# A change to a kernel

A Trainium2 kernel in raw Bass. Each change is traced through the code before it is run; then its result is given, and at the end why.

## The inputs

From the reference program:

~~~python
D_MODEL = 1024
BATCH = 1
SEQ = 256
DEPTH = 2
GRID_W = 64
CTX_LEN = 256
N_MIXERS = 3
Q_BLOCK = 128
ROPE_THETA = 10000.0
NORM_EPS = 1e-6
N_MOD = 6
MLA_HEADS = 8
MLA_Q_LORA = 512
MLA_KV_LORA = 256
MLA_NOPE = 128
MLA_ROPE = 64
MLA_V = 128
CONV_WIDTH = 3
CONV_DIM = D_MODEL
GQA_HEADS = 16
GQA_KV_HEADS = 8
GQA_HEAD_DIM = 128
MOE_GROUPS = 4
MOE_EXPERTS_PER_GROUP = 8
MOE_EXPERTS = MOE_GROUPS * MOE_EXPERTS_PER_GROUP
MOE_TOP_K = 2
MOE_FF = 512
MOE_BLOCK = 128
HEAD_DIM = 64
ATTN_Q_HEADS = D_MODEL // (2 * HEAD_DIM)
ATTN_KV_HEADS = max(1, ATTN_Q_HEADS // 4)
RET_HEADS = D_MODEL // (2 * HEAD_DIM)
ATTN_WIDTH = ATTN_Q_HEADS * HEAD_DIM
KV_WIDTH = ATTN_KV_HEADS * HEAD_DIM
RET_WIDTH = RET_HEADS * HEAD_DIM
MIX_WIDTH = ATTN_WIDTH + RET_WIDTH
IN_WIDTH = ATTN_WIDTH + 2 * KV_WIDTH + 4 * RET_WIDTH
WINDOW = 128
ATTN_BLOCK = 128
RET_CHUNK = 128
RET_THETA = 10000.0
D_FF = ((8 * D_MODEL // 3 + 127) // 128) * 128
LN_EPS = 1e-5
GN_EPS = 1e-6
def setup_inputs(seed=0):
    out = dict(first_inputs(seed))
    for name, value in second_inputs(seed + 1).items():
        if name != "x":
            out[name + "_2"] = value
    return out
def setup_inputs(seed=0):
    import zlib
    import numpy as np
    out = dict(_drawn_inputs(seed))
    spreads = {}
    factors = {'mla_g_q': 8.0,
     'mla_g_kv': 6.688,
     'moe_b_group': 12.473,
     'attn_sinks_2': 37.618,
     'norm_ffn_g': 3.768,
     'moe_b_expert': 6.032}
    for name, (base, spread) in spreads.items():
        noise = np.random.default_rng([zlib.crc32(name.encode()), seed]).standard_normal(out[name].shape)
        drawn = base * np.exp(spread * noise) if base else spread * noise
        out[name] = __import__('jax').numpy.asarray(drawn.astype(out[name].dtype))
    for name, factor in factors.items():
        out[name] = (out[name] * factor).astype(out[name].dtype)
    return out
~~~

## The kernel

This version passes the check below. Parts that the changes do not touch are left out, as marked.

~~~python
from contextlib import ExitStack
import concourse.bass as bass
import numpy as np
from concourse import mybir
F32 = mybir.dt.float32
F32R = mybir.dt.float32r
I32 = mybir.dt.int32
ACT = mybir.ActivationFunctionType
ALU = mybir.AluOpType
X = mybir.AxisListType.X
P = 128
D = 1024
KD = D // P
TL = 256
TA = 512
# ... lines 16 to 18 left out
NOPE, ROPE, DV = 128, 64, 128
QW = NOPE + ROPE
MLA_SCALE = float(QW) ** -0.5
GRID_W = 64
GROUPS, PER_GROUP = 4, 8
EXPERTS = GROUPS * PER_GROUP
FF = 512
FT = FF // P
CAP = P // 2
OUT_OF_BOUNDS = 4096.0
# ... lines 29 to 31 left out
HD = 64
# ... lines 33 to 36 left out
RING = 6
# ... lines 38 to 45 left out
def blocks_of(tokens):
    return EXPERTS + 2 * tokens // (CAP + 1) + 2
def shape_constants():
# ... lines 49 to 51 left out
    before = np.triu(np.ones((P, P), f), 1)
    iota = np.tile(np.arange(P, dtype=f), (P, 1))
    lane = np.arange(P)[:, None] + P * np.arange(4)[None, :]
    place = np.concatenate([2 * lane + 1, 2 * lane + 2, lane + 1], axis=1).astype(f)
    half = (np.arange(P)[:, None] // CAP - 2).astype(f)
    base = np.concatenate([ident, ones, before, iota, place, half], axis=1)
    def angles(pos, half, theta):
        freq = theta ** (-np.arange(half, dtype=f) / f(half))
        return (pos.astype(f)[:, None] * freq[None, :].astype(f)).astype(f)
    rows, cols = np.repeat(np.arange(TL // GRID_W), GRID_W), np.tile(np.arange(GRID_W), TL // GRID_W)
    quarter = ROPE // 4
    ang = np.concatenate([angles(p, quarter, f(10000.0)).T for p in (rows, rows, cols, cols)], axis=0)
# ... lines 64 to 69 left out
    mla = np.concatenate([cos, sin, turn], axis=1)
    pos = np.arange(TL, dtype=f)
    half = HD // 2
    inv = (f(10000.0) ** (-np.arange(0, HD, 2, dtype=f) / f(HD))).astype(f)
    a = (pos[:, None] * inv[None, :]).astype(f).T
    a = np.concatenate([a, a, a, a], axis=0)
    inv = (f(1.0) / (f(10000.0) ** np.linspace(0.0, 1.0, half, dtype=f))).astype(f)
    r = (pos[:, None] * inv[None, :]).astype(f).T
    r = np.repeat(r, 2, axis=0)
    r = np.concatenate([r, r], axis=0)
    turn_a, turn_r = np.zeros((P, P), f), np.zeros((P, P), f)
    for b in range(0, P, HD):
        for i in range(half):
            turn_a[b + half + i, b + i] = -1.0
            turn_a[b + i, b + half + i] = 1.0
# ... lines 85 to 90 left out
    mask = np.concatenate([own, prev, own], axis=1)
# ... lines 92 to 94 left out
    mix = np.concatenate([np.cos(a), np.sin(a), np.cos(r), np.sin(r), turn_a, turn_r, head_mean, mask,
                          ones / f(D)] + decay, axis=1).astype(f)
# ... lines 97 to 109 left out
    def __init__(self, sem, base=0, per_turn=0):
        self.sem, self.base, self.n, self.per_turn = sem, base, base, per_turn
class Lane:
    def __init__(self, eng, line, spare):
        self.eng, self.line, self.spare, self.turn, self.last = eng, line, spare, None, None
    def wait(self, signal, value):
        value += signal.base
        if self.turn is not None and signal.per_turn:
            value = self.turn * signal.per_turn + value
        self.eng.wait_ge(signal.sem, value)
    def inc(self, ins, signal=None):
        signal = signal or self.line
        ins.then_inc(signal.sem, 1)
        signal.n += 1
        self.last = (signal, signal.n - signal.base)
    def join(self):
        self.wait(*self.last)
    def settle(self):
        self.eng.sem_inc(self.spare.sem, 1)
def program(nc, xT, vec, base_c, mla_c, mix_c, w, out):
    ctx = ExitStack()
    with ctx:
# ... lines 132 to 138 left out
        def sig(name, per_turn=0):
            return Signal(ctx.enter_context(nc.semaphore(name)), 0, per_turn)
        reused = {}
        def shared(name, count, turns=0):
            if name not in reused:
                reused[name] = [ctx.enter_context(nc.semaphore(name)), 0]
            sem, base = reused[name]
            reused[name][1] += count
            return Signal(sem, base, count * turns)
        ring_at = used_bytes[0]
        ring = sb("ring", [P, RING, SLOT])
        XT = sb("XT", [P, KD, TA])
# ... lines 151 to 153 left out
        BASE = sb("BASE", [P, 4 * P + 13])
        RS = sb("RS", [P, 2, TA])
        MOD = [sb(f"MOD{l}", [P, 48, 2]) for l in range(2)]
# ... lines 157 to 160 left out
        ps = ctx.enter_context(nc.psum_tensor("ps", [P, 8, 512], F32))
        IDENT, ONES, BEFORE, IOTA = (BASE[:, i * P:(i + 1) * P] for i in range(4))
        PLACE = BASE[:, 4 * P:4 * P + 12].rearrange("p (c t) -> p c t", c=3)
        HALF_ROW = BASE[:, 4 * P + 12:4 * P + 13]
        def vcol(name, width, shift=0):
            return VECS[:, VEC[name] + shift:VEC[name] + shift + width]
        def carver():
            used = [0]
            def take(width):
                at = used[0]
                used[0] += width
                assert used[0] <= ARENA_W, (used[0], ARENA_W)
                return arena[:, at:at + width]
# ... lines 174 to 180 stand in the diff
        mix_in = sig("mix_in")
        stages_done = sig("stages_done")
        slot_in = [sig(f"slot_in{i}") for i in range(RING)]
        spare = sig("spare")
        line = {e: sig(f"line_{e}") for e in ("pe", "act", "dve", "pool")}
        loop_line = {"act": sig("loop_line_act", ACT_PER_LAYER), "dve": sig("loop_line_dve", DVE_PER_LAYER)}
        loads, frees, arrivals, place_of, before = [], [], [], [], []
# ... lines 188 to 211 left out
        def slot_ready(L, n, later=0):
# ... lines 213 to 224 left out
        def end(L, name):
            if L.last:
                L.join()
            L.eng.sem_inc(stages_done.sem, 1)
# ... lines 229 to 234 left out
        class Opening:
            SLOTS = 4
            def __init__(self):
                self.cond = sig("mod_cond")
                self.rows = sig("mod_rows")
# ... lines 240 to 252 left out
                for s in range(self.SLOTS):
                    plan(columns(w["w_mod"][0], 512 * s, 512 * (s + 1)), (KD, 512), (self.rows, s + 1), s)
            def weights(self, s):
                return slot(self.first + s).rearrange("p (k n) -> p k n", k=KD)
            def pe(self, L):
# ... lines 258 to 271 left out
                for s in range(self.SLOTS):
# ... lines 273 to 280 left out
                    L.inc(mm, self.rows)
# ... lines 282 to 285 left out
            def act(self, L):
# ... lines 287 to 291 left out
                for k in range(0, KD, 2):
                    L.inc(act.activation(A[:, k, :], XT[:, k, :], ACT.Square), self.sq_act)
                def keep_rows(s):
                    L.eng.wait_ge(self.rows.sem, s + 1)
# ... lines 296 to 303 left out
                for k in range(KD):
                    L.eng.wait_ge(self.scaled.sem, k + 1)
                    a = A[:, k, 0:TL]
                    L.inc(act.activation(a, a, ACT.Identity, bias=MOD[0][:, k, 0:1], scale=GAIN[0][:, 0, k, 0:1]), self.done_lat)
                end(L, "act")
            def dve(self, L):
# ... lines 310 to 313 left out
                for k in range(1, KD, 2):
                    L.inc(v.tensor_tensor(A[:, k, :], XT[:, k, :], XT[:, k, :], ALU.mult), self.sq_dve)
# ... lines 316 to 318 left out
                L.inc(v.tensor_scalar(RS[:, 0, :], ps[:, 6, :], 1.0 / D, NORM_EPS, ALU.mult, ALU.add), self.var)
                L.eng.wait_ge(self.std.sem, 1)
                L.inc(v.reciprocal(RS[:, 0, :], RS[:, 0, :]))
                L.join()
                for k in range(KD):
                    L.inc(v.tensor_tensor(A[:, k, :], XT[:, k, :], RS[:, 0, :], ALU.mult), self.scaled)
                L.eng.wait_ge(self.turned.sem, self.SLOTS)
                add_bias(L, 0, ps[:, 0, 0:32], 0, 16)
                L.join()
                L.inc(make_gain(L, 0, 0), self.gains)
                L.join()
                for k in range(KD):
                    a = A[:, k, TL:TA]
                    L.inc(v.tensor_scalar(a, a, GAIN[0][:, 0, k, 1:2], MOD[0][:, k, 1:2], ALU.mult, ALU.add), self.done_ctx)
                end(L, "dve")
        def add_bias(L, l, rows, c0, c1):
            b = vcol("b_mod", 48, 48 * l)
            L.inc(L.eng.tensor_tensor(MOD[l][:, c0:c1, :], rows.rearrange("p (c a) -> p c a", a=2),
                                      b[:, c0:c1].unsqueeze(2).to_broadcast([P, c1 - c0, 2]), ALU.add))
        def make_gain(L, l, which):
            g = vcol("norm_ffn" if which else "norm_mix", KD, KD * l).unsqueeze(2).to_broadcast([P, KD, 2])
            at = KD * (3 * which + 1)
            return L.eng.scalar_tensor_tensor(out=GAIN[l][:, which], in0=MOD[l][:, at:at + KD, :], scalar=1.0, in1=g,
                                              op0=ALU.add, op1=ALU.mult)
        class LaterMods:
# ... lines 344 to 354 left out
            def plan(self, count):
                for _ in range(count):
# ... lines 357 to 361 left out
            def step(self, L, name, n):
                j, k = n // KD, n % KD
                i = (self.POOL_SLOTS if name == "pool" else self.DVE_SLOTS)[j]
                wk = slot(self.slots[i]).rearrange("p (k n) -> p k n", k=KD)[:, k, :]
                acc = ACC[name][j % 2]
                if k == 0:
                    slot_ready(L, self.slots[i])
                    if j >= 2:
                        L.eng.wait_ge(self.turned[name].sem, j - 1)
                    ins = L.eng.tensor_scalar(acc, wk, CONDS[:, 0:1], None, ALU.mult)
                else:
                    L.eng.wait_ge(self.summed[name].sem, n)
                    if name == "dve":
                        ins = L.eng.scalar_tensor_tensor(out=acc, in0=wk, scalar=CONDS[:, k:k + 1], in1=acc, op0=ALU.mult, op1=ALU.add)
                    else:
                        L.inc(L.eng.tensor_scalar(PROD, wk, CONDS[:, k:k + 1], None, ALU.mult))
                        L.join()
                        ins = L.eng.tensor_tensor(acc, acc, PROD, ALU.add)
                L.inc(ins, self.summed[name])
# ... lines 381 to 406 left out
        class Norm:
# ... lines 408 to 425 left out
            def act(self, L):
# ... lines 427 to 429 left out
                T = self.T
# ... lines 431 to 459 left out
            def dve(self, L):
# ... lines 461 to 463 left out
                T = self.T
# ... lines 465 to 558 left out
        take = carver()
# ... lines 560 to 570 left out
        PROD = take(TA)
        CONDS = take(KD)
        SMALL = take(16)
        PL = [arena[:, 8 * TA + 4 * D + i * 2 * TA:8 * TA + 4 * D + (i + 1) * 2 * TA].rearrange("p (j n) -> p j n", j=2) for i in range(2)]
# ... lines 575 to 580 left out
        class Mla:
            PAIRS, UNITS_Q = 4, 8
# ... lines 583 to 621 left out
            def pe(self, L):
# ... lines 623 to 696 left out
                def scores(u):
                    p, q = u // 2, u % 2
                    rows = slice(q * P, (q + 1) * P)
# ... lines 700 to 704 left out
                    for j in range(2):
                        half = slice(j * ROPE, (j + 1) * ROPE)
# ... lines 707 to 726 left out
                def output_tile(m, heads):
# ... lines 728 to 731 left out
                    bank = (7, 0, 1, 2, 3, 4, 5, 7)[m]
# ... lines 733 to 752 left out
                for u in range(self.UNITS_Q):
# ... lines 754 to 756 left out
                    if u % 2 == 0:
                        if p + 1 < self.PAIRS:
                            queries(p + 1)
                        else:
                            L.eng.wait_ge(self.q_ready.sem, self.PAIRS)
# ... lines 762 to 767 left out
                    if u % 2 == 0 and p + 1 < self.PAIRS:
# ... lines 769 to 771 left out
                    if u % 2 == 0 and p + 1 < self.PAIRS:
# ... lines 773 to 790 left out
            def act(self, L):
# ... lines 792 to 826 left out
                for u in range(self.UNITS_Q):
# ... lines 828 to 832 left out
                    if q == 0 and p + 1 < self.PAIRS:
# ... lines 834 to 839 left out
                    if q == 0 and p + 1 < self.PAIRS:
# ... lines 841 to 845 left out
            def dve(self, L):
# ... lines 847 to 849 left out
                def normalise_latents(i):
# ... lines 851 to 860 left out
                    L.join()
# ... lines 862 to 865 left out
                def rotate_keys():
                    r = slice(0, ROPE)
# ... lines 868 to 870 left out
                    L.join()
                    for j in range(2):
                        L.inc(dve.tensor_tensor(KPE[j * ROPE:(j + 1) * ROPE, 0:TL], T1[r], QR[r], ALU.add), self.latents)
                    L.join()
                def rotate(p):
# ... lines 876 to 880 left out
                    L.join()
                    L.inc(dve.tensor_tensor(QR, QR, T1, ALU.add), self.q_ready)
                    L.join()
                def largest(u):
# ... lines 885 to 887 left out
                    L.join()
                    L.inc(dve.tensor_scalar(NEG[q], MAXS[q], -MLA_SCALE, None, ALU.mult), self.neg)
                def normalise(u):
# ... lines 891 to 893 left out
                    L.join()
# ... lines 895 to 904 left out
                done = 30
                for u in range(self.UNITS_Q):
                    later.steps(L, done, done + 2)
# ... lines 908 to 912 left out
                    later.steps(L, done + 2, done + 6)
                    done += 6
                L.eng.wait_ge(self.outs_copied.sem, self.UNITS_Q)
                add_bias(L, 0, ps[:, 6, TL:TL + 64], 16, 48)
                L.join()
                L.inc(make_gain(L, 0, 1), self.rows_read)
                total = KD * len(later.DVE_SLOTS)
                for m in range(KD):
                    L.eng.wait_ge(self.y_tiles.sem, m + 1)
                    xs = XT[:, m, 0:TL]
                    L.inc(dve.scalar_tensor_tensor(out=xs, in0=ps[:, (7, 0, 1, 2, 3, 4, 5, 7)[m], 0:TL],
                                                   scalar=MOD[0][:, 2 * KD + m, 0:1], in1=xs, op0=ALU.mult, op1=ALU.add), self.y_added)
                    last = min(done + 5, total)
                    later.steps(L, done, last)
                    done = last
                later.steps(L, done, total)
# ... lines 929 to 931 left out
                L.join()
# ... lines 933 to 935 left out
        def gated_tile(L, l, which, tokens, ready, value, bank, m):
            L.wait(ready, value)
            for c in range(tokens // TL):
                xs = XT[:, m, c * TL:(c + 1) * TL]
                L.inc(L.eng.scalar_tensor_tensor(out=xs, in0=ps[:, bank, c * TL:(c + 1) * TL],
                                                 scalar=MOD[l][:, 3 * KD * which + 2 * KD + m, c:c + 1], in1=xs,
                                                 op0=ALU.mult, op1=ALU.add))
        class Moe:
            def __init__(self, l, tokens, norm):
                self.l, self.T, self.NT, self.norm = l, tokens, tokens // P, norm
                self.NB = blocks_of(tokens)
                NT = self.NT
# ... lines 948 to 957 left out
                self.counts = shared("moe_counts", 1)
                self.counts_kept = shared("moe_counts_kept", 1)
                self.firsts = shared("moe_firsts", 1)
# ... lines 961 to 972 stand in the diff
                self.gated = sig(f"moe{l}_gated")
                self.multiplied = sig(f"moe{l}_multiplied")
                self.hidden_turned = sig(f"moe{l}_hidden_turned")
# ... lines 976 to 989 stand in the diff
                NT, NB = self.NT, self.NB
                take = carver()
# ... lines 992 to 998 stand in the diff
                self.GP, self.GB, self.CG, self.OG = (tiles(GROUPS) for _ in range(4))
                self.GW, self.GS = tiles(1), tiles(1)
                self.TMP = tiles(EXPERTS)
                self.EL, self.EB, self.ES, self.CE = (tiles(PER_GROUP) for _ in range(4))
                self.OE = [tiles(PER_GROUP) for _ in range(2)]
                self.WT = [tiles(1) for _ in range(2)]
                self.WS = tiles(1)
                self.O32 = [tiles(EXPERTS) for _ in range(2)]
                self.BOTH = tiles(EXPERTS)
                self.RANK = [tiles(1) for _ in range(2)]
                self.QUOT = [tiles(1) for _ in range(2)]
                self.BLK = [tiles(1) for _ in range(2)]
                self.CNT, self.NBLK = take(P), take(P)
                self.FIRST = take(EXPERTS + 1)
# ... lines 1013 to 1026 stand in the diff
                return weight.rearrange("(j p c) n -> p j (c n)", j=2, p=P)
            def weights(self, a, which):
                wv = slot(self.first + 3 * a + which)
                if which == 2:
                    return wv.rearrange("p (c n) -> p c n", c=FT)
                return wv.rearrange("p (j c n) -> p j c n", j=2, c=4)
            def arrived(self, eng, pair, a, which):
# ... lines 1034 to 1041 stand in the diff
                for k in range(KD):
                    L.wait(self.norm.done, (k + 1) * self.T // TL)
                    mm = pe.matmul(ps[0:36, 7, 0:self.T], router[:, k, :], A[:, k, 0:self.T], start=k == 0, stop=k == KD - 1)
                L.inc(mm, self.logits_made)
                L.wait(self.logits_copied, 1)
                for t in range(NT):
                    mm = pe.transpose(ps[:, 0, 36 * t:36 * t + 36], self.SUM[0:36, t * P:(t + 1) * P], IDENT[0:36, 0:36])
                L.inc(mm, self.logits)
                for t in range(NT):
                    if t >= 2:
                        L.wait(self.rows_kept, t - 1)
                    for k in range(KD):
                        mm = pe.transpose(ps[:, 1 + 2 * (t % 2) + k // 4, k % 4 * P:(k % 4 + 1) * P],
                                          A[:, k, t * P:(t + 1) * P], IDENT)
# ... lines 1056 to 1062 left out
                for t in range(NT):
                    mm = pe.matmul(ps[0:EXPERTS, 6, 0:P], self.BOTH[:, t, :], ONES, start=t == 0, stop=t == NT - 1)
                L.inc(mm, self.counts)
                L.wait(self.counts_kept, 1)
                L.inc(pe.matmul(ps[:, 0, 0:EXPERTS + 1], self.NBLK[0:EXPERTS, :], BEFORE[0:EXPERTS, 0:EXPERTS + 1],
                                start=True, stop=True), self.firsts)
                for t in range(NT):
                    for c in range(2):
                        L.wait(self.places, 2 * t + c + 1)
                        mm = pe.matmul(ps[:, 6, 0:2 * NB], self.AT_PLACE[t][c],
                                       self.AT_BLOCK[t][c].rearrange("p c b -> p (c b)"),
                                       start=t + c == 0, stop=2 * t + c == 2 * NT - 1)
# ... lines 1075 to 1085 stand in the diff
                    for a in range(2):
                        gate, up, down = (self.weights(a, i) for i in range(3))
                        for which in range(2):
                            self.arrived(pe, pair, a, which)
                        lo, hi = self.range_of(pe, pair, a)
                        with pe.Fori(lo, hi) as b:
                            pe.wait_ge(self.x_kept.sem, b + 1)
                            pe.sem_inc(spare.sem, 1)
                            for k in range(KD):
                                c, j = k // 2, k % 2
                                x = self.XB[:, c, j * CAP:(j + 1) * CAP]
                                pe.matmul(ps[0:CAP, 0, :], x, gate[:, j, c, :], start=k == 0, stop=k == KD - 1)
                                mm = pe.matmul(ps[CAP:P, 0, :], x, up[:, j, c, :], start=k == 0, stop=k == KD - 1)
                            mm.then_inc(self.hidden.sem, 1)
# ... lines 1100 to 1126 stand in the diff
                             for i in range(2))
            def count_of(self, eng):
                return eng.value_load(self.FIRSTI[0:1, EXPERTS:EXPERTS + 1], min_val=EXPERTS, max_val=self.NB - 2)
            def act(self, L):
                act, NT = L.eng, self.NT
                begin(L, "act")
                def store_rows(t):
# ... lines 1134 to 1138 left out
                    L.join()
# ... lines 1140 to 1148 left out
                L.wait(self.table_kept, 1)
# ... lines 1150 to 1153 left out
                with act.Fori(0, EXPERTS // 2) as pair:
                    for a in range(2):
                        lo, hi = self.range_of(act, pair, a)
                        with act.Fori(lo, hi) as b:
                            act.wait_ge(self.hidden.sem, b + 1)
# ... lines 1159 to 1175 stand in the diff
                begin(L, "dve")
                def lanes(ap, n):
                    return ap.to_broadcast([P, NT, n])
                def row(ap, n):
                    return ap.unsqueeze(1).to_broadcast([P, NT, n])
                def step(ins, signal=None):
                    L.inc(ins, signal)
                    L.join()
                def first_of_largest(values, n, cand, one_hot):
                    step(v.tensor_reduce(self.M1[:, :, 0], values, X, ALU.max))
                    step(v.tensor_tensor(cand, values, lanes(self.M1, n), ALU.is_ge))
                    step(v.scalar_tensor_tensor(out=cand, in0=cand, scalar=-64.0, in1=row(IOTA[:, 0:n], n),
                                                op0=ALU.mult, op1=ALU.add))
                    step(v.tensor_reduce(self.M1[:, :, 0], cand, X, ALU.min))
                    step(v.tensor_tensor(one_hot, cand, lanes(self.M1, n), ALU.is_equal))
# ... lines 1191 to 1203 left out
                L.inc(v.tensor_copy(self.SUM[0:36, 0:self.T], ps[0:36, 7, 0:self.T]), self.logits_copied)
# ... lines 1205 to 1220 left out
                for c in range(2):
                    first_of_largest(self.EB, PER_GROUP, self.CE, self.OE[c])
                    pick(self.WT[c], self.ES, self.OE[c], PER_GROUP)
# ... lines 1224 to 1227 left out
                step(v.tensor_tensor(self.WS, self.WT[0], self.WT[1], ALU.add))
                step(v.reciprocal(self.WS, self.WS))
                step(v.tensor_tensor(self.WS, self.WS, self.GW, ALU.mult))
                for c in range(2):
                    step(v.tensor_tensor(self.WT[c], self.WT[c], self.WS, ALU.mult))
                L.wait(self.counts, 1)
                step(v.tensor_copy(self.CNT[0:EXPERTS, :], ps[0:EXPERTS, 6, 0:P]))
                step(v.tensor_scalar(self.NBLK[0:EXPERTS, :], self.CNT[0:EXPERTS, :], float(CAP), 1.0, ALU.is_gt, ALU.add))
                for r in range(2, -(-self.T // CAP)):
                    step(v.scalar_tensor_tensor(out=self.NBLK[0:EXPERTS, :], in0=self.CNT[0:EXPERTS, :], scalar=float(r * CAP),
                                                in1=self.NBLK[0:EXPERTS, :], op0=ALU.is_gt, op1=ALU.add))
                v.sem_inc(self.counts_kept.sem, 1)
                L.wait(self.firsts, 1)
                step(v.tensor_copy(self.FIRST, ps[:, 0, 0:EXPERTS + 1]))
                step(v.tensor_copy(self.FIRSTI, self.FIRST))
                for c in range(2):
                    step(v.tensor_tensor(self.TMP, ps[:, 5, 0:32 * NT].rearrange("p (t e) -> p t e", t=NT), self.O32[c], ALU.mult))
                    step(v.tensor_reduce(self.RANK[c][:, :, 0], self.TMP, X, ALU.add))
                    pick(self.BLK[c], row(self.FIRST[:, 0:EXPERTS], EXPERTS), self.O32[c], EXPERTS)
                    step(v.tensor_scalar(self.QUOT[c], self.RANK[c], float(CAP), None, ALU.is_ge))
                    for r in range(2, -(-self.T // CAP)):
                        step(v.scalar_tensor_tensor(out=self.QUOT[c], in0=self.RANK[c], scalar=float(r * CAP), in1=self.QUOT[c],
                                                    op0=ALU.is_ge, op1=ALU.add))
                    step(v.tensor_tensor(self.BLK[c], self.BLK[c], self.QUOT[c], ALU.add))
                    step(v.scalar_tensor_tensor(out=self.RANK[c], in0=self.QUOT[c], scalar=-float(CAP), in1=self.RANK[c],
                                                op0=ALU.mult, op1=ALU.add))
                for t in range(NT):
                    for c in range(2):
                        L.inc(v.tensor_scalar(self.AT_PLACE[t][c].rearrange("p (j a) -> p j a", j=2),
# ... lines 1257 to 1271 stand in the diff
                        with v.Fori(lo, hi) as b:
                            v.wait_ge(self.gated.sem, b + 1)
# ... lines 1274 to 1311 stand in the diff
                                         in_offset=bass.IndirectOffsetOnAxis(ap=self.IDXG, axis=0),
                                         bounds_check=2 * self.T - 1, oob_is_err=False).then_inc(self.gathered.sem, 16)
                gather(slice(0, 1), 1)
                g.wait_ge(self.gathered.sem, 16)
                g.wait_ge(self.block_turned.sem, 1)
                gather(slice(1, 2), 2)
                with g.Fori(0, blocks) as b:
                    g.wait_ge(self.gathered.sem, b * 16 + 32)
# ... lines 1320 to 1337 stand in the diff
        CZ = take(4 * TL).rearrange("p (m t) -> p m t", m=4)
        BZ = take(KD * TL).rearrange("p (m t) -> p m t", m=KD)
        conv_at = arena_at + 4 * (4 * TL + 4 * (TL + 2) + 4 * TL + KD * TL)
# ... lines 1341 to 1344 left out
        class Conv:
            def __init__(self):
# ... lines 1347 to 1354 left out
                pieces = [columns(win, part * D + half * 512, part * D + half * 512 + 512)
                          for half in range(2) for part in (1, 2, 0)]
# ... lines 1357 to 1363 left out
            def round_stream(self, L, k):
                L.wait(norms[2].done, k + 1)
# ... lines 1366 to 1421 left out
            def dve(self, L):
# ... lines 1423 to 1432 left out
                for i in range(4 * KD):
                    part, t = i // 4, i % 4
                    m, kind = 4 * (part // 3) + t, part % 3 if i < self.y_first else None
                    if kind == 1:
# ... lines 1437 to 1439 left out
                    if kind == 2:
# ... lines 1441 to 1446 left out
                    if kind == 1:
                        L.join()
                        L.inc(v.tensor_scalar(CZ[:, t, :], CU[:, t, 0:TL], taps[:, 0, m:m + 1], None, ALU.mult))
                        for j in (1, 2):
                            L.join()
                            L.inc(v.scalar_tensor_tensor(out=CZ[:, t, :], in0=CU[:, t, j:j + TL], scalar=taps[:, j, m:m + 1],
                                                         in1=CZ[:, t, :], op0=ALU.mult, op1=ALU.add))
                        L.join()
                    if kind == 2 and t:
                        split_gated(m - 1)
                    if kind == 2 and t == 3:
                        split_gated(m)
                end(L, "dve")
        take = carver()
# ... lines 1461 to 1463 left out
        QA, QT, KR = (take(4 * TL).rearrange("p (m t) -> p m t", m=4) for _ in range(3))
# ... lines 1465 to 1468 left out
        RAW = [take(TL) for _ in range(2)]
        R1, R2 = take(TL), take(TL)
        SC, PT = (take(2 * 3 * P).rearrange("p (j n) -> p j n", j=2) for _ in range(2))
        RETAINED = [SC, PT]
        MAXES = take(6).rearrange("p (j c) -> p j c", j=2)
        NEG_P, SINK_NEG, SUMS_P, SINK_EXP, DEN_P = (take(4).rearrange("p (j b) -> p j b", j=2) for _ in range(5))
# ... lines 1475 to 1478 left out
        YS = place("YS", [P, KD, 2, TL], F32R, ys_at)
# ... lines 1480 to 1492 left out
        class Ffn:
# ... lines 1494 to 1531 left out
            def round_weights(self, L, u, later=0):
                n, source, _ = self.unit(u)
# ... lines 1534 to 1616 left out
        VALUE_UNIT, GATE_UNIT, Y_UNIT, B_UNIT = 12, 16, 20, 24
        class Mixer:
            ROTATED = ([("ka", 0)] + [("qa", t) for t in range(4)] + [("qr", t) for t in range(4)] + [("kr", t) for t in range(4)])
            VALUE_STEP, GATE_STEP, STEPS = 13, 17, 21
            PAIRS = 4
# ... lines 1622 to 1673 left out
            def unit(self, u):
                if u >= Y_UNIT:
                    j, half = 6 + (u - Y_UNIT) % 4, (u - Y_UNIT) // 4
# ... lines 1677 to 1917 left out
            def act(self, L):
# ... lines 1919 to 1947 left out
                for i in range(self.STEPS):
# ... lines 1949 to 1962 left out
                    if i == 5:
                        L.wait(self.values, 2)
                        L.inc(act.copy(VA, ps[:, 5:7, 0:P]), self.values_kept)
                        act.sem_inc(self.values_kept.sem, 1)
# ... lines 1967 to 2010 left out
            def dve(self, L):
# ... lines 2012 to 2128 left out
                for i in range(4):
                    self.units_used(L, B_UNIT + i + 1)
                    xs = XT[:, 2 * i:2 * i + 2, 0:TL]
# ... lines 2132 to 2168 left out
        block = ctx.enter_context(nc.Block())
        @block.sync
        def _(sp):
            sp.dma_start(VECS[:, :], vec).then_inc(const_in.sem, 16)
            sp.dma_start(BASE[:, :], base_c).then_inc(const_in.sem, 16)
            sp.dma_start(XT[:, :, :], xT).then_inc(x_in.sem, 16)
# ... lines 2175 to 2181 left out
            while n < len(loads):
                moe = next((m for m in moes if m.first == n - RING), None)
# ... lines 2184 to 2187 left out
                sp.wait_ge(moe.table_kept.sem, moe.table_kept.base + 1)
                def blocks_through(e):
                    return sp.value_load(moe.FIRSTI[0:1, bass.ds(e + 1, 1)], min_val=1, max_val=moe.NB - 2)
                with sp.Fori(0, EXPERTS // 2 - 1) as pair:
                    for a in range(2):
                        e = pair * 2 + (2 + a)
                        blocks = blocks_through(pair * 2 + a)
                        for j, name in enumerate(("moe_w_gate", "moe_w_up", "moe_w_down")):
                            freed = moe.hidden if j < 2 else moe.down
                            sp.wait_ge(freed.sem, blocks)
# ... lines 2198 to 2203 left out
                sp.wait_ge(moe.down.sem, blocks_through(EXPERTS - 2))
                sp.sem_inc(spare.sem, 1)
                n += 3 * EXPERTS - RING
            sp.wait_ge(stages_done.sem, 3 * (len(first_stack) + 1 + LAYERS * len(layer)))
            sp.dma_start(out, XT[:, :, 0:TL]).then_inc(const_in.sem, 16)
            sp.wait_ge(const_in.sem, 48)
        @block.gpsimd
        def _(pool):
# ... lines 2212 to 2216 left out
        def _(act):
# ... lines 2218 to 2231 left out
        def _(pe):
            L = Lane(pe, line["pe"], spare)
            pe.sem_inc(ffns[0].w_used.sem, UNITS)
# ... lines 2235 to 2242 left out
        def _(dve):
# ... lines 2244 to 2286 left out
def kernel(**inputs):
# ... lines 2288 to 2291 left out
    def given(name, a):
        arrays[name] = np.ascontiguousarray(a)
        return nc.dram_tensor(name, arrays[name].shape, mybir.dt.from_np(arrays[name].dtype), kind="ExternalInput").ap()
# ... lines 2295 to 2304 left out
~~~

## The check

Each version is built for the chip and then run in the instruction-level simulator with its race detector on. The run must end, and the outputs must be finite and agree with the reference within bounds. A version can fail by a data race, a semaphore race, a deadlock, NaN or inf, wrong values, a read of memory that it has not written, or a refusal by the build. The simulator fills memory that was never written with NaN and refuses most reads of bytes that still belong to an earlier tile. The race detector takes semaphore waits and drains, with what follows from them, as order. Queue order serves between TensorE's matmuls and transposes, except in the row-tile case below; on another engine it does not order a compute instruction's write after an earlier compute instruction's read, whatever the distance. It also counts as data races, when nothing orders them, two engines on one PSUM bank and 32-partition quadrant, reads included; two matmuls from different row tiles of one tiling mode into one bank and quadrant; and two Pool instructions in which different Q7 cores both read or both write the same 16 partitions, the cores being counted from each operand's start partition. A wait on an engine's compute instruction covers its earlier compute instructions. Most reads of SBUF or PSUM bytes last written under another tensor's name are refused, padding included.

## Change 1, to the kernel above

~~~diff
--- before.py
+++ after.py
@@ -174,7 +174,6 @@
             take.used = lambda: used[0]
             return take
         f_rows = nc.dram_tensor("f_rows", [TL, D], F32, kind="Internal").ap()
-        y_rows = nc.dram_tensor("y_rows", [2 * TL, D], F32, kind="Internal").ap()
         const_in = sig("const_in")
         x_in = sig("x_in")
         mla_in = sig("mla_in")
@@ -961,12 +960,9 @@
                 self.places = shared("moe_places", 2 * NT)
                 self.table = shared("moe_table", 1)
                 self.table_kept = shared("moe_table_kept", 1)
-                self.sum_turned = shared("moe_sum_turned", NT)
-                self.sum_made = shared("moe_sum_made", NT)
-                self.sum_added = shared("moe_sum_added", NT)
-                self.scattered_all = shared("moe_scattered_all", 1)
+                self.combined = shared("moe_combined", 2)
+                self.gathered_all = shared("moe_gathered_all", 1)
                 self.rows_out = [shared(f"moe_rows_out{i}", 16 * NT // 2) for i in range(2)]
-                self.pairs_in = [shared(f"moe_pairs_in{i}", 16 * NT // 2) for i in range(2)]
                 self.block_turned = sig(f"moe{l}_block_turned")
                 self.x_kept = sig(f"moe{l}_x_kept")
                 self.hidden = sig(f"moe{l}_hidden")
@@ -976,14 +972,13 @@
                 self.h_kept = sig(f"moe{l}_h_kept")
                 self.down = sig(f"moe{l}_down")
                 self.y_kept = sig(f"moe{l}_y_kept")
-                self.stored = sig(f"moe{l}_stored")
+                self.combine_made = sig(f"moe{l}_combine_made")
+                self.columns_kept = sig(f"moe{l}_columns_kept")
                 self.index_g = sig(f"moe{l}_index_g")
-                self.index_s = sig(f"moe{l}_index_s")
                 self.gathered = sig(f"moe{l}_gathered")
-                self.scattered = sig(f"moe{l}_scattered")
                 self.first = len(loads)
                 for e in range(EXPERTS):
-                    done = (self.down, 0) if e < EXPERTS - 1 else (self.pairs_in[1], 16 * (NT // 2))
+                    done = (self.down, 0) if e < EXPERTS - 1 else (self.combined, 2)
                     plan(self.rows_of("moe_w_gate", w["moe_w_gate"][l][e]), (2, 4 * FF), done)
                     plan(self.rows_of("moe_w_up", w["moe_w_up"][l][e]), (2, 4 * FF), done)
                     plan(self.rows_of("moe_w_down", w["moe_w_down"][l][e]), (1, FT * D), done)
@@ -992,7 +987,8 @@
                 def tiles(n):
                     return take(NT * n).rearrange("p (t n) -> p t n", t=NT)
                 self.ROWS = [take(D) for _ in range(2)]
-                self.PAIRS = [take(2 * D).rearrange("p (c d) -> p c d", c=2) for _ in range(2)]
+                self.TOKEN, self.COMBINE = take(TL), take(TL)
+                self.COLUMNS = take(2)
                 self.SUM = take(D)
                 self.LOG = tiles(36)
                 self.M1, self.M2 = tiles(1), tiles(1)
@@ -1013,14 +1009,14 @@
                 self.FIRSTI = take(EXPERTS + 1).bitcast(I32)
                 self.AT_PLACE = [[take(P) for _ in range(2)] for _ in range(NT)]
                 self.AT_BLOCK = [[take(2 * NB).rearrange("p (c b) -> p c b", c=2) for _ in range(2)] for _ in range(NT)]
-                self.TAB, self.EMPTY = (take(2 * NB).rearrange("p (c b) -> p c b", c=2) for _ in range(2))
-                self.TABI = take(2 * NB).bitcast(I32).rearrange("p (c b) -> p c b", c=2)
-                self.IDXG, self.IDXS = take(1).bitcast(I32), take(1).bitcast(I32)
+                self.TAB = take(2 * NB).rearrange("p (c b) -> p c b", c=2)
+                self.ROW, self.EMPTY = (take(NB) for _ in range(2))
+                self.TABI = take(NB).bitcast(I32)
+                self.IDXG = take(1).bitcast(I32)
                 self.XG = take(512)
                 self.XB = take(512).rearrange("p (c a) -> p c a", c=4)
                 self.SG, self.H, self.YS = take(FF), take(FF), take(512)
                 self.HB = take(FT * CAP).rearrange("p (c t) -> p c t", c=FT)
-                self.SUMS = [self.SUM, take(D)]
             def rows_of(self, name, weight):
                 if name == "moe_w_down":
                     return weight.rearrange("(o p c) n -> p o (c n)", o=1, p=P)
@@ -1034,8 +1030,8 @@
                 n = self.first + 3 * a + which
                 eng.wait_ge(slot_in[place_of[n]].sem, pair * 16 + arrivals[n])
                 eng.sem_inc(spare.sem, 1)
-            def sum_by_features(self, t, k):
-                return ps[:, (5 if t % 2 == 0 else 3) + k // 4, k % 4 * P:(k % 4 + 1) * P]
+            def combined_tile(self, k):
+                return ps[:, (1, 4, 5, 6)[k // 2], k % 2 * TL:(k % 2 + 1) * TL]
             def pe(self, L):
                 pe, NT, NB = L.eng, self.NT, self.NB
                 router = vcol("router", KD * 36, self.l * KD * 36).rearrange("p (k n) -> p k n", k=KD)
@@ -1075,11 +1071,23 @@
                 L.inc(mm, self.table)
                 by_four = self.XG.rearrange("p (n c) -> p c n", c=4)
                 hidden_by_four = self.H.rearrange("p (n c) -> p c n", c=FT)
+                def combine(last=False):
+                    for i in range(4):
+                        for half in range(2):
+                            rows = slice(half * CAP, (half + 1) * CAP)
+                            mm = pe.matmul(self.combined_tile(4 * half + i), self.YS[rows, i * P:(i + 1) * P], self.COMBINE[rows, :],
+                                           start=False, stop=last and i % 2 == 1)
+                        if last and i % 2 == 1:
+                            L.inc(mm, self.combined)
                 def turn_block():
                     for c in range(4):
                         mm = pe.transpose(ps[:, 3, c * P:(c + 1) * P], by_four[:, c, :], IDENT)
                     mm.then_inc(self.block_turned.sem, 1)
                 L.wait(self.rows_kept, NT)
+                L.wait(self.table_kept, 1)
+                pe.wait_ge(self.y_kept.sem, 1)
+                for bank in (1, 4, 5, 6):
+                    pe.matmul(ps[:, bank, :], self.YS[:, 0:P], self.YS, start=True, stop=False)
                 pe.wait_ge(self.gathered.sem, 16)
                 turn_block()
                 with pe.Fori(0, EXPERTS // 2) as pair:
@@ -1100,27 +1108,29 @@
                             pe.wait_ge(self.gathered.sem, b * 16 + 32)
                             pe.sem_inc(spare.sem, 1)
                             turn_block()
+                            pe.wait_ge(self.y_kept.sem, b + 1)
+                            pe.sem_inc(spare.sem, 1)
+                            pe.wait_ge(self.combine_made.sem, b + 1)
+                            pe.sem_inc(spare.sem, 1)
+                            combine()
                             pe.wait_ge(self.multiplied.sem, b + 1)
                             pe.sem_inc(spare.sem, 1)
                             for c in range(FT):
                                 mm = pe.transpose(ps[:, 2, c * CAP:(c + 1) * CAP], hidden_by_four[0:CAP, c, :], IDENT[0:CAP, 0:CAP])
                             mm.then_inc(self.hidden_turned.sem, 1)
                             self.arrived(pe, pair, a, 2)
-                            pe.wait_ge(self.y_kept.sem, b + 1)
-                            pe.sem_inc(spare.sem, 1)
                             pe.wait_ge(self.h_kept.sem, b + 1)
                             pe.sem_inc(spare.sem, 1)
                             for c in range(FT):
                                 pe.matmul(ps[0:CAP, 7, :], self.HB[:, c, :], down[:, c, 0:512], start=c == 0, stop=c == FT - 1)
                                 mm = pe.matmul(ps[CAP:P, 7, :], self.HB[:, c, :], down[:, c, 512:D], start=c == 0, stop=c == FT - 1)
                             mm.then_inc(self.down.sem, 1)
-                for t in range(NT):
-                    L.wait(self.sum_made, t + 1)
-                    if t >= 2:
-                        L.wait(self.sum_added, t - 1)
-                    for k in range(KD):
-                        mm = pe.transpose(self.sum_by_features(t, k), self.SUMS[t % 2][:, k * P:(k + 1) * P], IDENT)
-                    L.inc(mm, self.sum_turned)
+                blocks = self.count_of(pe)
+                pe.wait_ge(self.y_kept.sem, blocks + 1)
+                pe.sem_inc(spare.sem, 1)
+                pe.wait_ge(self.combine_made.sem, blocks + 1)
+                pe.sem_inc(spare.sem, 1)
+                combine(last=True)
                 end(L, "pe")
             def range_of(self, eng, pair, a):
                 return tuple(eng.value_load(self.FIRSTI[0:1, bass.ds(pair * 2 + (a + i), 1)], min_val=i, max_val=self.NB - 2)
@@ -1159,17 +1169,10 @@
                             act.activation(self.SG[CAP:P], ps[0:CAP, 0, :], ACT.Silu).then_inc(self.gated.sem, 1)
                             act.wait_ge(self.block_turned.sem, b + 2)
                             keep_tokens()
-                            act.wait_ge(self.stored.sem, b + 1)
-                            act.sem_inc(spare.sem, 1)
                             act.wait_ge(self.down.sem, b + 1)
                             act.copy(self.YS, ps[:, 7, :]).then_inc(self.y_kept.sem, 1)
                 L.last = None
-                L.wait(self.scattered_all, 1)
-                for t in range(NT):
-                    if t >= 2:
-                        L.wait(self.sum_made, t - 1)
-                    act.dma_start(self.PAIRS[t % 2], y_rows[2 * P * t:2 * P * (t + 1), :].rearrange("(p c) d -> p c d", c=2))\
-                       .then_inc(self.pairs_in[t % 2].sem, 16)
+                L.wait(self.gathered_all, 1)
                 end(L, "act")
             def dve(self, L):
                 v, NT, NB = L.eng, self.NT, self.NB
@@ -1257,15 +1260,19 @@
                                               IOTA[:, 0:CAP].unsqueeze(1).to_broadcast([P, 2, CAP]),
                                               self.RANK[c][:, t, :], None, ALU.is_equal))
                         L.inc(v.tensor_scalar(self.AT_BLOCK[t][c][:, 0, :], IOTA[:, 0:NB], self.BLK[c][:, t, :],
-                                              PLACE[:, c, t:t + 1], ALU.is_equal, ALU.mult))
+                                              self.WT[c][:, t, :], ALU.is_equal, ALU.mult))
                         L.inc(v.tensor_scalar(self.AT_BLOCK[t][c][:, 1, :], IOTA[:, 0:NB], self.BLK[c][:, t, :],
                                               PLACE[:, 2, t:t + 1], ALU.is_equal, ALU.mult), self.places)
                 L.wait(self.table, 1)
                 tab = ps[:, 6, 0:2 * NB].rearrange("p (c b) -> p c b", c=2)
-                step(v.tensor_scalar(self.EMPTY, tab, 0.5, OUT_OF_BOUNDS, ALU.is_lt, ALU.mult))
-                step(v.tensor_scalar(self.TAB, tab, 2.0, HALF_ROW, ALU.mult, ALU.add))
-                step(v.tensor_tensor(self.TAB, self.TAB, self.EMPTY, ALU.add))
-                step(v.tensor_copy(self.TABI, self.TAB), self.table_kept)
+                step(v.tensor_scalar(self.EMPTY, tab[:, 1, :], 0.5, OUT_OF_BOUNDS, ALU.is_lt, ALU.mult))
+                step(v.tensor_scalar(self.ROW, tab[:, 1, :], 2.0, HALF_ROW, ALU.mult, ALU.add))
+                step(v.tensor_tensor(self.ROW, self.ROW, self.EMPTY, ALU.add))
+                step(v.tensor_copy(self.TAB, tab))
+                step(v.tensor_copy(self.TABI, self.ROW), self.table_kept)
+                for t in range(NT):
+                    L.inc(v.tensor_scalar(self.TOKEN[:, t * P:(t + 1) * P], IOTA, float(t * P + 1), None, ALU.add))
+                L.join()
                 with v.Fori(0, EXPERTS // 2) as pair:
                     for a in range(2):
                         lo, hi = self.range_of(v, pair, a)
@@ -1274,38 +1281,31 @@
                             v.tensor_tensor(self.H[0:CAP], self.SG[CAP:P], ps[CAP:P, 0, :], ALU.mult).then_inc(self.multiplied.sem, 1)
                             v.wait_ge(self.hidden_turned.sem, b + 1)
                             v.tensor_copy(self.HB.rearrange("p c t -> p (c t)"), ps[:, 2, 0:FT * CAP]).then_inc(self.h_kept.sem, 1)
-                def make_sum(t):
-                    L.wait(self.pairs_in[t % 2], 16 * (t // 2 + 1))
-                    if t >= 2:
-                        L.wait(self.sum_turned, t - 1)
-                    o = self.SUMS[t % 2]
-                    step(v.tensor_scalar(o, self.PAIRS[t % 2][:, 0, :], self.WT[0][:, t, :], None, ALU.mult))
-                    L.inc(v.scalar_tensor_tensor(out=o, in0=self.PAIRS[t % 2][:, 1, :], scalar=self.WT[1][:, t, :],
-                                                 in1=o, op0=ALU.mult, op1=ALU.add), self.sum_made)
-                make_sum(0)
-                for t in range(NT):
-                    if t + 1 < NT:
-                        make_sum(t + 1)
-                    L.wait(self.sum_turned, t + 1)
-                    for k in range(KD):
-                        xs = XT[:, k, t * P:(t + 1) * P]
-                        ins = v.scalar_tensor_tensor(out=xs, in0=self.sum_by_features(t, k),
-                                                     scalar=MOD[self.l][:, 5 * KD + k, t * P // TL:t * P // TL + 1], in1=xs,
-                                                     op0=ALU.mult, op1=ALU.add)
-                        L.inc(ins, self.sum_added if k == KD - 1 else None)
+                            v.tensor_copy(self.COLUMNS, self.TAB[:, :, bass.ds(b, 1)].rearrange("p c o -> p (c o)"))\
+                             .then_inc(self.columns_kept.sem, 1)
+                            v.wait_ge(self.columns_kept.sem, b + 1)
+                            v.tensor_scalar(self.COMBINE, self.TOKEN, self.COLUMNS[:, 1:2], self.COLUMNS[:, 0:1],
+                                            ALU.is_equal, ALU.mult).then_inc(self.combine_made.sem, 1)
+                L.last = None
+                for i in range(2):
+                    L.wait(self.combined, i + 1)
+                    for k in (2 * i, 2 * i + 1, 4 + 2 * i, 5 + 2 * i):
+                        xs = XT[:, k, 0:TL]
+                        L.inc(v.scalar_tensor_tensor(out=xs, in0=self.combined_tile(k), scalar=MOD[self.l][:, 5 * KD + k, 0:1], in1=xs,
+                                                     op0=ALU.mult, op1=ALU.add))
                 end(L, "dve")
             def pool(self, L):
                 g, NT = L.eng, self.NT
-                g.sem_inc(self.stored.sem, 1)
-                g.sem_inc(self.y_kept.sem, 1)
                 L.wait(self.logits_kept, 1)
                 g.memset(self.XG, 0.0).then_inc(self.index_g.sem, 1)
+                g.memset(self.YS, 0.0).then_inc(self.y_kept.sem, 1)
+                g.memset(self.COMBINE, 0.0).then_inc(self.combine_made.sem, 1)
                 L.wait(self.table_kept, 1)
                 for i in range(2):
                     L.wait(self.rows_out[i], 16 * (NT // 2))
                 blocks = self.count_of(g)
                 def gather(block, indices):
-                    g.tensor_copy(self.IDXG, self.TABI[:, 1, block]).then_inc(self.index_g.sem, 1)
+                    g.tensor_copy(self.IDXG, self.TABI[:, block]).then_inc(self.index_g.sem, 1)
                     g.wait_ge(self.index_g.sem, indices + 1)
                     g.sem_inc(spare.sem, 1)
                     g.indirect_dma_start(out=self.XG, out_offset=None, in_=f_rows.rearrange("t (j d) -> (t j) d", j=2),
@@ -1320,18 +1320,8 @@
                     g.wait_ge(self.block_turned.sem, b + 2)
                     g.sem_inc(spare.sem, 1)
                     gather(bass.ds(b + 2, 1), b + 3)
-                    g.tensor_copy(self.IDXS, self.TABI[:, 0, bass.ds(b, 1)]).then_inc(self.index_s.sem, 1)
-                    g.wait_ge(self.index_s.sem, b + 1)
-                    g.wait_ge(self.y_kept.sem, b + 2)
-                    g.sem_inc(spare.sem, 1)
-                    g.indirect_dma_start(out=y_rows.rearrange("r (j d) -> (r j) d", j=2),
-                                         out_offset=bass.IndirectOffsetOnAxis(ap=self.IDXS, axis=0),
-                                         in_=self.YS, in_offset=None, bounds_check=4 * self.T - 1,
-                                         oob_is_err=False).then_inc(self.scattered.sem, 16)
-                    g.wait_ge(self.scattered.sem, b * 16 + 16)
-                    g.sem_inc(self.stored.sem, 1)
                 g.wait_ge(self.gathered.sem, blocks * 16 + 32)
-                g.sem_inc(self.scattered_all.sem, 1)
+                g.sem_inc(self.gathered_all.sem, 1)
         take = carver()
         CG = take(4 * TL).rearrange("p (m t) -> p m t", m=4)
         CU = take(4 * (TL + 2)).rearrange("p (m t) -> p m t", m=4)
~~~

### Trace

1. Hunks in order.
- `y_rows` in DRAM goes.
- Signals: `sum_*`, `scattered_all`, `pairs_in`, `stored`, `index_s`, `scattered` go. `combined` (2), `gathered_all`, `combine_made`, `columns_kept` come. The last expert's slots are freed by `(self.combined, 2)`.
- Arena: `PAIRS` and the second `SUMS` go. `TOKEN`, `COMBINE` (256 each), `COLUMNS` (2), `ROW` come. `TABI` shrinks to NB.
- PE: banks 1, 4, 5, 6 are zeroed by a matmul, then `combine()` runs in every trip and once after the loop.
- ACT: the wait on `stored` and the pair loads go.
- DVE: the table carries `WT` and token+1. `TOKEN`, `COLUMNS`, `COMBINE` are written, and XT is updated from PSUM.
- Pool: memsets of `YS` and `COMBINE` come, the scatter goes.

2. Sizes. `f_rows` is `[TL, D]` and the old `y_rows` was `[2 * TL, D]`, so T = 256 and NT = 2. `TOKEN[:, t * P:(t + 1) * P]` for t = 0, 1 fills exactly 256. NB = 32 + 512//65 + 2 = 41. The arena loses 5120 columns of pairs and sum and gains about 514, so space is no concern. More semaphores are removed than added.

3. Table contents. `PLACE[:, 2, t]` is lane+1 = token+1. `TOKEN` is IOTA + t·128 + 1, so it holds 1..256. `ROW` = 2·(token+1) + HALF_ROW, with HALF_ROW −2 or −1: rows 2·token and 2·token+1, as before. Empty slots have 0, which gives +4096 and an out-of-bounds index that is skipped; 0 never equals a `TOKEN` value, so their `COMBINE` row is zero. `XG` is memset first, so empty slots hold finite old data. The weight sits in `TAB[:, 0]`, one nonzero product per slot. `AT_PLACE` repeats the 64 places for j = 0, 1, so partitions a and 64+a have the same token and weight.

4. Product. `YS` rows 0..63 hold features 0..511 and rows 64..127 hold 512..1023 (the two down outputs of bank 7). `combine` multiplies `YS[rows, i*P:(i+1)*P]` by `COMBINE[rows]`, giving feature tile 4·half + i by token. `combined_tile`: k 0,1 in bank 1; 2,3 in bank 4; 4,5 in bank 5; 6,7 in bank 6. This matches `MOD[self.l][:, 5 * KD + k, 0:1]`, the old column for tokens below 256.

5. Do the two row tiles (start rows 0 and 64) meet in a bank? Half 0 writes only banks 1 and 4, half 1 only 5 and 6. They never share one. The zeroing matmul uses all 128 rows and writes each of the four banks; is it ordered before a row tile? PE then issues `turn_block`, whose `block_turned` ACT awaits before `x_kept`, and PE awaits `x_kept >= 1` in trip 0 before `combine`. A semaphore chain closes it. Later trips are chained likewise through `x_kept`.

6. Written bits. The Trainium skill's PSUM page says that `first_mm` clears the bank over the written quadrants and sets the written columns, and that later matmuls without it add. The zeroing matmul covers 512 columns and 128 partitions of each bank, with value 0·0. Inside the loop other matmuls use banks 0, 2, 3, 7 only, so the bits in 1, 4, 5, 6 survive. `stop` falls on i = 1 and i = 3, the last write of each bank.

7. Are the four banks free at zeroing? Banks 1 and 4 took row transposes, covered by `L.wait(self.rows_kept, NT)`. Bank 5 is read for `RANK` and bank 6 for `tab`; both reads are joined before `step(v.tensor_copy(self.TABI, self.ROW), self.table_kept)`, and PE waits for that. `YS` is memset before `y_kept` 1. No overlap remains.

8. Trip 0 on PE: hidden needs `x_kept >= 1`, then `gathered >= 32`, `y_kept >= 1` and `combine_made >= 1`, both from Pool memsets; `combine` adds zero. Trip 1: `y_kept >= 2` is ACT's copy of block 0, `combine_made >= 2` is DVE's block 0. After the loop, `blocks + 1` of each: the final block. Nothing is lost or counted twice. Could another increment meet the wait for 1? ACT's needs `down >= 1` and DVE's needs `hidden_turned >= 1`, both issued by PE after that wait.

9. WAR on `YS`: ACT writes after `down >= b+1`, and PE issues `down` after `combine`; TensorE completes in order. Bank 7: PE's wait `y_kept >= b+1` moved earlier in the same trip but still precedes the down matmuls, so block b−1's copy is finished. The removed `stored` wait protected the scatter's read of `YS`, and that scatter is gone.

10. WAR on `COMBINE`: DVE writes after `hidden_turned >= b+1`, incremented by transposes after trip b's `combine`. `COLUMNS`: trip b+1's copy overwrites what trip b's `tensor_scalar` read, and Vector queue order does not serve. The chain is `combine_made` b+2, PE's wait in trip b+1, `hidden_turned` b+2, DVE's wait; that precedes the copy. The read after write is closed by `v.wait_ge(self.columns_kept.sem, b + 1)`.

11. Deadlock? PE trip b needs only block b−1 from ACT and DVE. ACT's copy needs `down`, DVE's `COMBINE` needs `hidden_turned`; both are already issued in trip b−1. Pool's gather b+2 needs `block_turned >= b+2`, from trip b before `combine`. The index count is 1 + 2 + b + 1 = b+4, as `indices + 1` asks. No cycle appears.

12. Tail. `combined` 1 follows i = 1: banks 1 and 5, tiles 0, 1, 4, 5; DVE's i = 0 reads `(0, 1, 4, 5)`. PE meanwhile writes 4 and 6, so no bank conflict. `combined` 2 covers 2, 3, 6, 7. `L.wait` adds the shared base for a second Moe. ACT's last `XB` write precedes its last `YS` copy, which PE awaits before its end. Pool's last gather is awaited before `gathered_all`, which ACT awaits.

13. Legality. `COLUMNS[:, 1:2]` and `[:, 0:1]` are fp32 pointer scalars; the lhsT and rhs of each half start on the same partition, 0 or 64; Pool's memsets touch SBUF only. `self.TAB[:, :, bass.ds(b, 1)].rearrange("p c o -> p (c o)")` merges a stride-41 axis of 2 with an axis of 1. That describes one regular axis; how the builder merges it is not printed.

14. Pool's new memsets come after `logits_kept`, hence after DVE's `begin`; the body of `begin` is left out, but the older `XG` memset carries the same dependency on DVE's progress in this stage, and the new buffers have no earlier use within it.

15. Weighing: no fault was followed to a failure. The riskiest new access is DVE's overwrite of `COMBINE` while PE may read it, closed by `v.wait_ge(self.hidden_turned.sem, b + 1)`. The residual doubt is the merged dynamic slice and the left-out planning lines. The forecast is a pass.

Verdict before the run: it passes the check (chance of passing: 82 in 100).

### Result

The version passed the check. It also gave the right result on a Trainium2 chip.

## Why change 1 passed

A near version failed with a data race:

~~~text
RaceCondition: Single-core race (core 0)
WRITE(CONV_WS_63) without proper synchronization with prior op READ(arena_59) that updates moe0_gathered to 560, but this WRITE only waited on moe0_gathered >= 544.
Prior Instruction I-810 :  PL DMACopy out=[dt.float32@arena_59_set+5436:[[17496, 128], [1, 512]]] in=[dt.float32@f_rows_set:[[512, 512], [1, 512]], dt.int32@arena_59_set+5435:[[17496, 128], [1, 1]], R[Pool_val_511_808]] queue=qPoolDynamic mode=Copy oob_is_err=False cce_op=AluOpType.bypass single_packet=False ant_dge_precooked=False  update:S[moe0_gathered]+=16
[cut]
~~~

From that version to this one:

~~~diff
--- before.py
+++ after.py
@@ -962,4 +962,5 @@
                 self.table_kept = shared("moe_table_kept", 1)
                 self.combined = shared("moe_combined", 2)
+                self.gathered_all = shared("moe_gathered_all", 1)
                 self.rows_out = [shared(f"moe_rows_out{i}", 16 * NT // 2) for i in range(2)]
                 self.block_turned = sig(f"moe{l}_block_turned")
@@ -1172,4 +1173,5 @@
                             act.copy(self.YS, ps[:, 7, :]).then_inc(self.y_kept.sem, 1)
                 L.last = None
+                L.wait(self.gathered_all, 1)
                 end(L, "act")
             def dve(self, L):
@@ -1320,5 +1322,5 @@
                     gather(bass.ds(b + 2, 1), b + 3)
                 g.wait_ge(self.gathered.sem, blocks * 16 + 32)
-                g.sem_inc(spare.sem, 1)
+                g.sem_inc(self.gathered_all.sem, 1)
         take = carver()
         CG = take(4 * TL).rearrange("p (m t) -> p m t", m=4)
~~~

The weak place is the Pool gather that nothing in the loop consumes. Pool's trip b issues the gather for block b+2, so `blocks` trips bring the gathers to `blocks`+2 and `gathered` to `blocks * 16 + 32`. PE's last trip waits only for `b * 16 + 32`, one gather (16) less. Stage ends are counted as `3 * (len(first_stack) + 1 + LAYERS * len(layer))` and come from pe, act and dve, so Pool's own final wait protects no other engine unless its signal is passed on.

In the near version Pool waited and then raised only `spare`. The message fits: 560 gives 33 blocks, and the 544 that the write relied on is likely PE's wait at b = 32. `CONV_WS_63` was then written over the arena while I-810, the last gather, had not been waited for. The access named is a READ of `arena_59`; the gather's only arena input is its index at +5435, so the pair is that read and a write into `CONV_WS_63`. The writing instruction is cut from the message.

Here `g.sem_inc(self.gathered_all.sem, 1)` follows the wait, and ACT's `L.wait(self.gathered_all, 1)` precedes `end(L, "act")`. Before the change, `scattered_all` carried the same order. The rule is the message's: here the reuse of the bytes must be ordered after the last gather's full count. The Trainium skill's DMA page likewise makes the full increment the completion.

The trace in hindsight. The forecast was right. Step 12 decided it: "Pool's last gather is awaited before `gathered_all`, which ACT awaits". It gets one sentence there, though; step 15 named the `COMBINE` overwrite as the riskiest access, while the near run broke on the last gather. Step 11's "PE trip b needs only block b−1 from ACT and DVE" holds for `combine` alone: in the same trip PE also waits for `multiplied` and `h_kept` at `b + 1`, which DVE makes for block b; these waits close no cycle, so its conclusion stands. Step 5's claim that ACT awaits `block_turned` before the first `x_kept` rested on left-out lines, and so did step 14's account of `begin`. The result settles step 13's doubt: the merged dynamic slice of `TAB` builds and gives the right values.

To carry over. When a change removes the final handshake of a loop that prefetches ahead, count the transfers still in flight after the last consumer's wait, and find the line that carries their full semaphore count into the stage's end before the buffer's bytes are reused.
